# A change to a kernel

A Trainium2 kernel in Tile for eight cores. Each change is traced through the code before it is run; then its result is given, and at the end why.

## The inputs

From the reference program:

~~~python
D_MODEL = 1024
BATCH = 1
SEQ = 1024
DEPTH = 2
GRID_W = 64
CTX_LEN = 256
N_HEADS = 8
N_KV_HEADS = 2
HEAD_DIM = 64
GROUP = N_HEADS // N_KV_HEADS
ATTN_W = N_HEADS * HEAD_DIM
KV_W = N_KV_HEADS * HEAD_DIM
SHORT_W = 512
SHORT_K = 3
CONF_W = 512
CONF_K = 31
N_BRANCH = 3
Q_BLOCK = 128
ROPE_THETA = 10000.0
RMS_EPS = 1e-6
LN_EPS = 1e-5
SPLIT_SIZES = (ATTN_W, KV_W, KV_W, ATTN_W,
               SHORT_W, SHORT_W, SHORT_W, SHORT_W,
               CONF_W, CONF_W, CONF_W,
               N_BRANCH * D_MODEL)
D_IN = sum(SPLIT_SIZES)
K_LO = ATTN_W
V_HI = ATTN_W + 2 * KV_W
kernel_name = "hybrid_gqa_shortconv_conformer_dit_block"
_drawn_inputs = setup_float32
def setup_float32(seed: int = 0) -> dict:
    key = jax.random.key(0)
    ks = jax.random.split(key, 24)
    f32 = jnp.float32
    beta = (8.0 * DEPTH) ** -0.25
    def nrm(k, shape, scale):
        return jax.random.normal(k, shape, f32) * scale
    return {
        "x": nrm(ks[0], (BATCH, SEQ, D_MODEL), 1.0),
        "c": nrm(ks[1], (BATCH, D_MODEL), 1.0),
        "ctx": nrm(ks[2], (BATCH, CTX_LEN, D_MODEL), 1.0),
        "c_ctx": nrm(ks[3], (D_MODEL,), 1.0),
        "w_mod": nrm(ks[4], (DEPTH, D_MODEL, 3 * D_MODEL), D_MODEL ** -0.5),
        "b_mod": nrm(ks[5], (DEPTH, 3 * D_MODEL), 0.02),
        "w_in": nrm(ks[6], (DEPTH, D_MODEL, D_IN), D_MODEL ** -0.5),
        "q_gain": 1.0 + nrm(ks[7], (DEPTH, HEAD_DIM), 0.02),
        "k_gain": 1.0 + nrm(ks[8], (DEPTH, HEAD_DIM), 0.02),
        "w_proj_attn": nrm(ks[9], (DEPTH, ATTN_W, D_MODEL), beta * ATTN_W ** -0.5),
        "w_short_conv": nrm(ks[10], (DEPTH, SHORT_K, SHORT_W), SHORT_K ** -0.5),
        "w_proj_short": nrm(ks[11], (DEPTH, SHORT_W, D_MODEL), beta * SHORT_W ** -0.5),
        "w_conf_dw": nrm(ks[12], (DEPTH, CONF_K, CONF_W), CONF_K ** -0.5),
        "b_conf_dw": nrm(ks[13], (DEPTH, CONF_W), 0.02),
        "conf_ln_g": 1.0 + nrm(ks[14], (DEPTH, CONF_W), 0.02),
        "conf_ln_b": nrm(ks[15], (DEPTH, CONF_W), 0.02),
        "w_proj_conf": nrm(ks[16], (DEPTH, CONF_W, D_MODEL), beta * CONF_W ** -0.5),
        "b_proj_conf": nrm(ks[17], (DEPTH, D_MODEL), 0.02),
        "w_out": nrm(ks[18], (DEPTH, D_MODEL, D_MODEL), beta * D_MODEL ** -0.5),
        "post_ln_g": 1.0 + nrm(ks[19], (DEPTH, D_MODEL), 0.02),
        "post_ln_b": nrm(ks[20], (DEPTH, D_MODEL), 0.02),
    }
def setup_float32(seed=0):
    import zlib
    import numpy as np
    out = dict(_drawn_inputs(seed))
    spreads = {}
    factors = {'ctx': 8.0,
     'c_ctx': 6.027,
     'b_mod': 6.147,
     'q_gain': 8.0,
     'k_gain': 8.0,
     'b_conf_dw': 8.0,
     'conf_ln_g': 58.661,
     'conf_ln_b': 53.441,
     'b_proj_conf': 35.364}
    for name, (base, spread) in spreads.items():
        noise = np.random.default_rng([zlib.crc32(name.encode()), seed]).standard_normal(out[name].shape)
        drawn = base * np.exp(spread * noise) if base else spread * noise
        out[name] = __import__('jax').numpy.asarray(drawn.astype(out[name].dtype))
    for name, factor in factors.items():
        out[name] = (out[name] * factor).astype(out[name].dtype)
    return out
def setup_inputs():
    return {k: jnp.asarray(v).astype(jnp.bfloat16) for k, v in setup_float32(0).items()}
~~~

## The kernel

This version passes the check below. Parts that the changes do not touch are left out, as marked.

~~~python
import numpy as np
import ml_dtypes
import concourse.bass as bass
from concourse import mybir
BF = mybir.dt.bfloat16
F32 = mybir.dt.float32
I32 = mybir.dt.int32
AF = mybir.ActivationFunctionType
OP = mybir.AluOpType
AX = mybir.AxisListType
GROUPS = [list(range(8))]
ALPHA = (2.0 * 2) ** 0.25
O_Q, O_KV, O_ZA, O_SB, O_SC, O_SH, O_ZS, O_CA, O_CG, O_ZC, O_G = (
    0, 512, 768, 1280, 1792, 2304, 2816, 3328, 3840, 4352, 4864)
KA, KVV, KC, KVC, KL, KW = 0, 256, 386, 450, 482, 546
def input_shard_spec():
    r = ("core_a", "core_b", "hbm")
    return {
        "x": (None, r, None),
        "ctx": (None, r, None),
        "w_mod": (None, None, r),
        "b_mod": (None, r),
    }
C_ID, C_PERM, C_1, C_MK, C_BLK, C_M32, C_N = 0, 128, 256, 259, 263, 265, 297
def _consts():
    p = np.arange(128)
    c = np.zeros((128, C_N), np.float32)
    c[:, C_ID:C_ID + 128] = np.eye(128)
    c[p, C_PERM + (p ^ 16)] = 1.0
    for i in range(3):
        c[:, C_1 + i] = 1.0 / (512 << i)
    for i in range(4):
        c[i, C_MK + i] = -1.0
        c[64 + i, C_MK + i] = -1.0
    c[p, C_BLK + p // 64] = 0.5 / 64
    c[p, C_M32 + p % 32] = 1.0
    return c.astype(ml_dtypes.bfloat16)
def _rope():
    n = np.arange(1024)
    fr = 10000.0 ** (-np.arange(16) / 16.0)
    tab = np.zeros((8, 128, 256), np.float32)
    for f in range(128):
        d = f % 64
        pos = (n // 64) if d < 32 else (n % 64)
        ang = pos * fr[d % 16]
        sgn = -1.0 if (d % 32) < 16 else 1.0
        tab[:, f, 0:128] = np.cos(ang).reshape(8, 128)
        tab[:, f, 128:256] = (sgn * np.sin(ang)).reshape(8, 128)
    return tab
def kernel(tc, ins, outs):
    nc = tc.nc
    V, S, G, PE = nc.vector, nc.scalar, nc.gpsimd, nc.tensor
    out = outs[0]
    const_d = nc.inline_tensor(_consts(), name="kconst")
    rope_d = nc.inline_tensor(_rope(), name="krope")
    pid_s = nc.sync.partition_id()
    pid_v = nc.vector.partition_id()
    from contextlib import ExitStack
    st = ExitStack()
    with st:
        P1 = st.enter_context(tc.sbuf_pool(name="persist", bufs=1))
        W2 = st.enter_context(tc.sbuf_pool(name="work2", bufs=2))
        WP = st.enter_context(tc.sbuf_pool(name="weights", bufs=1))
        PP = st.enter_context(tc.psum_pool(name="pproj", bufs=3))
        PS = st.enter_context(tc.psum_pool(name="patt", bufs=3))
        PO = st.enter_context(tc.psum_pool(name="pacc", bufs=2))
        RING = 12 * 8192
        ring = [0, 0]
        def wtile(shape):
            n = 2 * int(np.prod(shape[1:]))
            off = ring[1] if ring[1] + n <= RING else 0
            ring[0] += 1
            ring[1] = off + n
            i = ring[0]
            return WP.tile(shape, BF, name=f"w{i}", tag=f"w{i}", offset=off)
        chain = []
        mods = []
        def wdma(out_, in_, depth=3):
            h = out_.shape[1] // 2
            for a in (0, h):
                d = nc.sync.dma_start(out=out_[:, a:a + h], in_=in_[:, a:a + h])
                if len(chain) == 6:
                    tc.add_manual_dep(d.ins, mods[0].ins.name, mybir.DependencyInfo(mybir.DependencyClass.Sync, mybir.DependencyReason.DATA), reason="modulation first")
                if len(chain) >= depth:
                    tc.add_manual_dep(d.ins, chain[-depth].ins.name, mybir.DependencyInfo(mybir.DependencyClass.Sync, mybir.DependencyReason.DATA), reason="queue depth")
                chain.append(d)
        def pproj(dt=F32, n=512):
            return PP.tile([128, n], dt, name="pp", tag="pp")
        c_rows = P1.tile([22, 128], BF, name="c_rows")
        nc.sync.dma_start(out=c_rows[0:8, :], in_=ins["c"][0].rearrange("(k p) -> k p", p=128))
        S.dma_start(out=c_rows[8:16, :], in_=ins["c_ctx"].rearrange("(k p) -> k p", p=128))
        S.dma_start(out=c_rows[16:22, :], in_=ins["b_mod"].rearrange("l (c p) -> (l c) p", p=128))
        cst = P1.tile([128, C_N], BF, name="cst")
        S.dma_start(out=cst[:], in_=const_d[:, :])
        wm0 = wtile([128, 8, 384])
        wdma(wm0[:, :, 0:384], ins["w_mod"][0].rearrange("(k p) n -> p k n", p=128))
        x_nat = P1.tile([128, 1024], BF, name="x_nat", tag="tA")
        ctx_nat = P1.tile([32, 1024], BF, name="ctx_nat", tag="tB")
        S.dma_start(out=x_nat[:], in_=ins["x"][0])
        S.dma_start(out=ctx_nat[:], in_=ins["ctx"][0])
        ident, perm = (cst[:, a:a + 128] for a in (C_ID, C_PERM))
        blk2 = cst[:, C_BLK:C_BLK + 2]
        prm = P1.tile([100, 128], BF, name="prm")
        row = 0
        R = {}
        for nm in ("q_gain", "k_gain"):
            R[nm] = row
            nc.sync.dma_start(out=prm[row:row + 2, :].rearrange("r (h d) -> r h d", h=2), in_=ins[nm][:, :].unsqueeze(1).to_broadcast([2, 2, 64]))
            row += 2
        rope = P1.tile([128, 256], F32, name="rope")
        dwr = []
        for l in range(2):
            t = P1.tile([128, 128], BF, name=f"dwr{l}")
            V.memset(t[:], 0.0)
            dwr.append(t)
        def load_params_a():
            nc.sync.dma_start(out=rope[:], in_=rope_d[bass.ds(pid_s, 1)].squeeze(0))
        def load_params_b():
            row = 4
            for nm, n in (("w_short_conv", 24), ("b_conf_dw", 8), ("conf_ln_g", 8), ("conf_ln_b", 8),
                          ("b_proj_conf", 16), ("post_ln_g", 16), ("post_ln_b", 16)):
                src = ins[nm]
                src = src.rearrange("l k (c p) -> (l k c) p", p=128) if nm == "w_short_conv" else \
                    src.rearrange("l (c p) -> (l c) p", p=128)
                nc.sync.dma_start(out=prm[row:row + n, :], in_=src)
                R[nm] = row
                row += n
        def load_dwr(l):
            w = ins["w_conf_dw"][l]
            for j in range(4):
                nm_ = 8 if j < 3 else 7
                nc.sync.dma_start(out=dwr[l][0:16 * nm_, 32 * j:32 * j + 32],
                                  in_=w[bass.ds(j, nm_, 4), :].rearrange("m (a i) -> m a i", i=32))
        def wchunk_cols(l, col, n):
            t = wtile([128, 8, n])
            wdma(t[:, :, 0:n], ins["w_in"][l].rearrange("(k p) n -> p k n", p=128)[:, :, col:col + n])
            return t
        pc = pproj(BF, 1024)
        PE.transpose(pc[:, 0:22], c_rows[:], ident[0:22, 0:22])
        cth = P1.tile([128, 16], F32, name="cth")
        S.activation(cth[:], pc[:, 0:16], AF.Tanh, scale=0.5)
        csi0 = P1.tile([128, 16], F32, name="csi0")
        V.scalar_tensor_tensor(csi0[:], cth[:], 1.0, pc[:, 0:16], OP.add, OP.mult)
        csi = P1.tile([128, 2, 16], BF, name="csi")
        V.tensor_scalar(csi[:, 0, :], csi0[:], 0.5, None, OP.mult)
        V.scalar_tensor_tensor(csi[:, 1, :], csi0[:], 0.5, csi[:, 0, :], OP.mult, OP.subtract)
        csk = P1.tile([128, 8, 4], BF, name="csk")
        V.tensor_copy(csk[:].rearrange("p k (s v) -> p s v k", s=2), csi[:].rearrange("p s (v k) -> p s v k", v=2))
        bmT = P1.tile([128, 6], F32, name="bmT")
        V.tensor_copy(bmT[:], pc[:, 16:22])
        modc = [P1.tile([128, 24, 2], F32, name=f"modc{l}") for l in range(2)]
        def mod_layer(l, wm):
            ps = pproj()
            for c in range(3):
                for k in range(8):
                    PE.matmul(ps[:, 4 * c:4 * c + 4], wm[:, k, 128 * c:128 * c + 128], csk[:, k, :], start=(k == 0), stop=(k == 7))
            pv = ps[:, 0:12].rearrange("p (c v) -> p c v", v=4)
            snd = P1.tile([128, 3, 2], F32, name=f"mod_tx{l}")
            V.tensor_tensor(snd[:], pv[:, :, 0:2], bmT[:, 3 * l:3 * l + 3].unsqueeze(2).to_broadcast([128, 3, 2]), OP.add)
            mods.append(V.tensor_tensor(snd[:], snd[:], pv[:, :, 2:4], OP.add))
            dst = modc[l][:].rearrange("p (r c) v -> p r (c v)", c=3)
            with tc.collective(replica_groups=GROUPS, shared_outs=[dst], sems=1, stream="mod") as cc:
                (rs,) = cc.sems
                inc = cc.remote_dma_broadcast_einops(dst, snd[:].rearrange("p c v -> p (c v)"), remote_sem=rs, repeat="R p c -> S p R c")
                cc.wait_inc(rs, inc, acquire=[dst])
        def mod_cols(l):
            V.tensor_scalar(modc[l][:, 8:16, :], modc[l][:, 8:16, :], 1.0, None, OP.add)
            V.tensor_scalar(modc[l][:, 16:24, :], modc[l][:, 16:24, :], 0.5, None, OP.mult)
        mod_layer(0, wm0)
        permf = P1.tile([128, 128], F32, name="permf")
        V.tensor_copy(permf[:], perm)
        qa = [P1.tile([128, 4, 160], BF, name=f"qa{g}") for g in range(2)]
        kvs = P1.tile([128, KW], BF, name="kvs")
        kvrx = P1.tile([128, 8, KW], BF, name="kvrx")
        vc = P1.tile([128, 2, 130], BF, name="vc")
        V.memset(kvs[:], 0.0)
        V.memset(kvs[64:68, 0:128], 1.0)
        V.memset(kvs[0:4, 128:256], 1.0)
        V.memset(kvs[64:68, KC:KC + 32], 1.0)
        V.memset(kvs[0:4, KC + 32:KC + 64], 1.0)
        for g in range(2):
            V.memset(qa[g][:], 0.0)
            V.memset(kvs[:, KVV + 65 * g + 64:KVV + 65 * g + 65], 2.0)
            V.memset(vc[:, :, 65 * g + 64:65 * g + 65], 2.0)
        hrx = P1.tile([128, 10, 256], BF, name="hrx")
        V.memset(hrx[:, 0, :], 0.0)
        V.memset(hrx[:, 9, :], 0.0)
        hs = P1.tile([128, 4, 64], BF, name="hs")
        V.memset(hs[:], 0.0)
        hp = P1.tile([128, 4, 224], BF, name="hp")
        V.memset(hp[:], 0.0)
        sp = P1.tile([128, 4, 164], BF, name="sp")
        xT = P1.tile([128, 8, 160], BF, name="xT", tag="xT")
        axT = P1.tile([128, 8, 160], BF, name="axT")
        for hf in range(2):
            px = pproj(BF, 1024)
            pxv = px[:, 0:640].rearrange("p (k n) -> p k n", n=160)
            for kk in range(4):
                k = 4 * hf + kk
                PE.transpose(pxv[:, kk, 0:128], x_nat[:, 128 * k:128 * k + 128], ident)
                PE.transpose(pxv[:, kk, 128:160], ctx_nat[:, 128 * k:128 * k + 128], ident[0:32, 0:32])
            V.tensor_copy(xT[:, 4 * hf:4 * hf + 4, :], pxv)
            S.activation(axT[:, 4 * hf:4 * hf + 4, :], pxv, AF.Copy, scale=ALPHA)
        prT = P1.tile([128, 100], F32, name="prT")
        shT = P1.tile([128, 24], BF, name="shT")
        hcb = P1.tile([128, 8], F32, name="hcb")
        hcg = P1.tile([128, 8], F32, name="hcg")
        def params_a():
            pd = pproj(BF, 1024)
            PE.transpose(pd[:, 0:4], prm[0:4, :], ident[0:4, 0:4])
            V.tensor_copy(prT[:, 0:4], pd[:, 0:4])
        def params_b():
            pd = pproj(BF, 1024)
            PE.transpose(pd[:, 0:100], prm[:], ident[0:100, 0:100])
            V.tensor_copy(prT[:, 4:100], pd[:, 4:100])
            a = R["w_short_conv"]
            V.tensor_scalar(shT[:], pd[:, a:a + 24], 0.5, None, OP.mult)
            V.tensor_scalar(hcb[:], prT[:, R["conf_ln_b"]:R["conf_ln_b"] + 8], 0.5, None, OP.mult)
            V.tensor_scalar(hcg[:], prT[:, R["conf_ln_g"]:R["conf_ln_g"] + 8], 0.5, None, OP.mult)
        def pcol(nm, l, i=0, n=None):
            nn = {"b_proj_conf": 8, "post_ln_g": 8, "post_ln_b": 8, "q_gain": 1, "k_gain": 1}.get(nm, 4)
            c0 = R[nm] + l * nn + i
            return prT[:, c0:c0 + (n or 1)]
        u = P1.tile([128, 8, 160], BF, name="u")
        ulo = P1.tile([128, 8, 32], BF, name="ulo")
        ah1 = P1.tile([128, 8, 128], BF, name="ah1")
        def rsqrt(h, n, dsts):
            y = W2.tile([128, n], F32, name="nw_y", tag=f"nwy{n}")
            t = W2.tile([128, n], F32, name="nw_t", tag=f"nwt{n}")
# ... lines 230 to 242 left out
        def ln_cols(zt, zq, nk, ones, cx):
# ... lines 244 to 250 left out
            mn = W2.tile([128, n], F32, name="lnm", tag=f"lnm{n}")
            V.tensor_copy(mn[:], pst[:, 0:n])
            x = W2.tile([128, n], F32, name="lnx", tag=f"lnx{n}")
            V.scalar_tensor_tensor(x[:], mn[:], 0.5, mn[:], OP.mult, OP.mult)
            V.scalar_tensor_tensor(x[:], pst[:, n:2 * n], 0.5e-5, x[:], OP.add, OP.subtract)
            yb = W2.tile([128, 2, n], BF, name="lnyb", tag=f"lnyb{n}")
# ... lines 257 to 263 left out
            ab = W2.tile([128, 2, 160], BF, name="lnab", tag="lnab")
            S.activation(ab[:, :, 0:nt], pb[:, 0:2 * nt].rearrange("p (i n) -> p i n", n=nt), AF.Copy)
            return ab
        def make_D(l):
            pd = pproj(BF, 1024)
            PE.transpose(pd[:, 0:128], dwr[l][:], ident)
            wd = P1.tile([128, 128], BF, name="wd", tag="wd")
            V.tensor_scalar(wd[:], pd[:, 0:128], 0.5, None, OP.mult)
            D = P1.tile([128, 128, 32], BF, name="D", tag="D")
            mk = cst[:, C_M32:C_M32 + 32].unsqueeze(1)
            for i in range(4):
                G.tensor_tensor(D[:, 32 * i:32 * i + 32, :], wd[:, 32 * i:32 * i + 32].unsqueeze(2).to_broadcast([128, 32, 32]),
                                mk.to_broadcast([128, 32, 32]), OP.mult)
            return D
        def make_sg(l):
            sg = P1.tile([128, 12, 128], BF, name="sg", tag="sg")
            src = shT[:, 12 * l:12 * l + 12]
            G.affine_select(out=sg[:], in_=src.unsqueeze(2).to_broadcast([128, 12, 128]),
                            pattern=[[0, 12], [-1, 128]], compare_op=OP.is_equal, fill=0.0, base=0, channel_multiplier=1)
            return sg
        params_a()
        mod_cols(0)
        uc32 = P1.tile([128, 8, 32], F32, name="uc32")
# ... lines 287 to 296 left out
        def layer(l):
# ... lines 298 to 307 left out
            def mm(ps, w, n):
                for k in range(8):
                    PE.matmul(ps, w(k), u[:, k, 0:n], start=(k == 0), stop=(k == 7))
            def proj(w, cols, n):
                ps = pproj()
                v = ps[:, 0:len(cols) * n].rearrange("p (c n) -> p c n", n=n)
                for i, c in enumerate(cols):
                    mm(v[:, i, :], (lambda k: w[:, k, 128 * c:128 * c + 128]), n)
                return v
            def norm_stat(pv, n, cx):
                nn = 160 if cx else 128
                sq = W2.tile([128, 4, 160], BF, name="sq", tag="sq", bufs=1)
                S.activation(sq[:, 0:n, 0:nn], pv, AF.Square)
                nc_ = 4 * n if cx else 2 * n
                pss = PO.tile([128, 512], F32, name="pss", tag="po")
# ... lines 323 to 326 left out
                x = W2.tile([128, 16], F32, name="ssx", tag="ssxc")
                V.tensor_scalar(x[:, 0:nc_], pss[:, 0:nc_], 0.5e-6, None, OP.add)
                y = W2.tile([128, 16], F32, name="ssy", tag="ssy")
                yhl = W2.tile([128, 2, 16], BF, name="yhl", tag="yhl")
                rsqrt(x[:, 0:nc_], nc_, [yhl[:, 0, 0:nc_], y[:, 0:nc_]])
                V.tensor_tensor(yhl[:, 1, 0:nc_], y[:, 0:nc_], yhl[:, 0, 0:nc_], OP.subtract)
                return yhl
            def norm_rope(pv, n, j0, ntot, yhl, cx, gain, sink):
                nn = 160 if cx else 128
                py = PO.tile([128, 512], F32, name="py", tag="po")
# ... lines 337 to 345 left out
                qn = W2.tile([128, n, nn], qdt, name="qn", tag="qn")
                V.scalar_tensor_tensor(qn[:], pv, gain, yv, OP.mult, OP.mult)
                return lambda: rope_stage(qn, n, ntot, sink)
            def rope_stage(qn, n, ntot, sink):
                pr = PO.tile([128, 512], F32, name="pr", tag="po")
                prv = pr[:, 0:n * 128].rearrange("p (c n) -> p c n", n=128)
                PE.matmul(prv, permf[:] if l == 0 else perm, qn[:, :, 0:128], start=True, stop=True)
                t1 = W2.tile([128, n, 128], F32, name="rt1", tag="rt", bufs=3)
                cosb = rope[:, 0:128].unsqueeze(1).to_broadcast([128, n, 128])
                sinb = rope[:, 128:256].unsqueeze(1).to_broadcast([128, n, 128])
                (V if ntot == 1 else G).tensor_tensor(t1[:], qn[:, :, 0:128], cosb, OP.mult)
                t2 = W2.tile([128, n, 128], F32, name="rt2", tag="rt", bufs=3)
                V.tensor_tensor(t2[:], prv, sinb, OP.mult)
                sink(t1, t2, qn)
# ... lines 360 to 374 left out
            def ksink(t1, t2, qn):
                V.tensor_tensor(kvs[0:64, 0:128], t1[0:64, 0, :], t2[0:64, 0, :], OP.add)
                V.tensor_tensor(kvs[64:128, 128:256], t1[64:128, 0, :], t2[64:128, 0, :], OP.add)
                for g in range(2):
                    b = slice(64 * g, 64 * g + 64)
                    V.tensor_copy(kvs[b, KC + 32 * g:KC + 32 * g + 32], qn[b, 0, 128:160])
                    if l == 0:
                        V.tensor_tensor(kvs[b, KL + 32 * g:KL + 32 * g + 32], qn[b, 0, 128:160], kvs[b, KC + 32 * g:KC + 32 * g + 32], OP.subtract)
            qraw = P1.tile([128, 4, 160], F32, name="qraw")
            def q_proj(h):
                ps = pproj()
                v = ps[:, 0:2 * nt].rearrange("p (c n) -> p c n", n=nt)
                for i in range(2):
                    j = 2 * h + i
                    for k in range(8):
                        for g in range(2):
                            PE.matmul(v[64 * g:64 * g + 64, i, :], w_q[:, k, 256 * g + 64 * j:256 * g + 64 * j + 64], u[:, k, 0:nt], start=(k == 0), stop=(k == 7))
                S.activation(qraw[:, 2 * h:2 * h + 2, 0:nt], v, AF.Copy)
            def qsink(j0):
                def f(t1, t2, qn):
                    jj = slice(j0, j0 + 2)
                    V.tensor_tensor(qa[0][0:64, jj, 0:128], t1[0:64], t2[0:64], OP.add)
                    G.tensor_tensor(qa[1][64:128, jj, 0:128], t1[64:128], t2[64:128], OP.add)
                    if l == 0:
                        V.tensor_copy(qa[0][0:64, jj, 128:160], qn[0:64, :, 128:160])
                        G.tensor_copy(qa[1][64:128, jj, 128:160], qn[64:128, :, 128:160])
                return f
            kraw = P1.tile([128, 1, 160], F32, name="kraw")
            S.activation(kraw[:], kv_, AF.Copy)
# ... lines 404 to 406 left out
            kr()
            with tc.collective(replica_groups=GROUPS, shared_outs=[kvrx[:, :, 0:kw]], sems=1, stream="kv") as cc:
                (rs,) = cc.sems
                inc = cc.remote_dma_broadcast_einops(kvrx[:, :, 0:kw], kvs[:, 0:kw], remote_sem=rs, repeat="R p c -> S p R c")
                cc.wait_inc(rs, inc, acquire=[kvrx[:, :, 0:kw]])
            if last:
                zn, agb = pend.pop()
# ... lines 414 to 421 left out
            def conf_g(h):
                pg = proj(w_cg, [2 * h, 2 * h + 1], nt)
                tg = W2.tile([128, 2, 160], BF, name="tg", tag="ev", bufs=6)
                S.activation(tg[:, :, 0:nt], pg, AF.Tanh, scale=0.5)
                tgs[h] = tg
            def conf_a(h):
                tg = tgs[h]
                pa = proj(w_ca, [2 * h, 2 * h + 1], nt)
                V.scalar_tensor_tensor(hp[:, 2 * h:2 * h + 2, 15:143], tg[:, :, 0:128], 1.0, pa[:, :, 0:128], OP.add, OP.mult)
                if l == 0:
                    V.scalar_tensor_tensor(hp[:, 2 * h:2 * h + 2, 173:205], tg[:, :, 128:160], 1.0, pa[:, :, 128:160], OP.add, OP.mult)
# ... lines 433 to 440 left out
            W = {}
            def short_a(h):
                if h == 0:
                    W["sc"] = wchunk_cols(l, O_SC, 512)
                pg = proj(W["sc"], [2 * h, 2 * h + 1], nt)
                tg = W2.tile([128, 2, 160], BF, name="tg2", tag="tg2")
                S.activation(tg[:, :, 0:nt], pg, AF.Copy)
                W["tg", h] = tg
            def short_b(h):
                if h == 0:
                    W["sh"] = wchunk_cols(l, O_SH, 512)
                pa = proj(W["sh"], [2 * h, 2 * h + 1], nt)
                tg = W["tg", h]
                V.tensor_tensor(sp[:, 2 * h:2 * h + 2, 1:129], tg[:, :, 0:128], pa[:, :, 0:128], OP.mult)
                if l == 0:
                    V.tensor_tensor(sp[:, 2 * h:2 * h + 2, 131:163], tg[:, :, 128:160], pa[:, :, 128:160], OP.mult)
            hdst = hrx[:, 1:9, :]
            def halo_send():
# ... lines 459 to 462 left out
                if l == 0:
# ... lines 464 to 466 left out
                    G.tensor_copy(hs[:, :, 63:64], sp[:, :, 131:132])
                with tc.collective(replica_groups=GROUPS, shared_outs=[hdst], sems=1, stream="halo") as cc:
                    (rs,) = cc.sems
                    inc = cc.remote_dma_broadcast_einops(hdst, hs[:].rearrange("p c e -> p (c e)"), remote_sem=rs, repeat="R p c -> S p R c")
                    cc.wait_inc(rs, inc, acquire=[hdst])
                if l == 0:
                    params_b()
# ... lines 474 to 479 left out
            gt = P1.tile([128, 24, 160], BF, name="gt", tag="gt")
            def gate_unit(q, h):
                if h == 0:
                    W["g", q] = wchunk_cols(l, O_G + 512 * q, 512)
                pg = proj(W["g", q], [2 * h, 2 * h + 1], nt)
                S.activation(gt[:, 4 * q + 2 * h:4 * q + 2 * h + 2, 0:nt], pg, AF.Tanh, scale=0.5)
            def silu_unit(col, name, h):
                if h == 0:
                    W[name] = wchunk_cols(l, col, 512)
                    W[name + "t"] = P1.tile([128, 4, 160], BF, name=name, tag=name)
                t = W[name + "t"]
                pz = proj(W[name], [2 * h, 2 * h + 1], nt)
                th = W2.tile([128, 2, 160], BF, name="th", tag="ev", bufs=6)
                S.activation(th[:, :, 0:nt], pz, AF.Tanh, scale=0.5)
                V.scalar_tensor_tensor(t[:, 2 * h:2 * h + 2, 0:nt], th[:, :, 0:nt], 1.0, pz, OP.add, OP.mult)
            nv = 190 if l == 0 else 128
            hw = nv + 28
            H = [P1.tile([128, 4, 218], BF, name=f"H{q}") for q in range(4)]
            hc2 = P1.tile([128, 4, 160], BF, name="hc2")
            hq = P1.tile([128, 4, 160], BF, name="hq")
# ... lines 500 to 515 left out
            def conv_unit(c):
                Dv = W["D"][:].rearrange("p (m c q) i -> p m c q i", m=8, q=4)
                pcv = pproj()
                for m_ in range(8):
                    for q in range(4):
                        PE.matmul(pcv[32 * q:32 * q + 32, 0:nv], Dv[:, m_, c, q, :], H[q][:, c, 4 * m_:4 * m_ + nv], start=(m_ == 0), stop=(m_ == 7), tile_position=(0, 32 * q))
                b_ = pcol("b_conf_dw", l, c)
                V.tensor_scalar(hc2[:, c, 0:128], pcv[:, 0:128], b_, None, OP.add)
                if l == 0:
                    V.tensor_scalar(hc2[:, c, 128:160], pcv[:, 158:190], b_, None, OP.add)
                V.tensor_tensor(hq[:, c, 0:nt], hc2[:, c, 0:nt], hc2[:, c, 0:nt], OP.mult)
            def conf_ln():
# ... lines 528 to 531 left out
                s1 = P1.tile([128, 4, 160], BF, name="s1", tag="s1")
                for c in range(4):
                    th = W2.tile([128, 160], BF, name="thc", tag="thc")
                    S.activation(th[:, 0:nt], hn[:, c, 0:nt], AF.Tanh, scale=hcg[:, 4 * l + c:4 * l + c + 1], bias=hcb[:, 4 * l + c:4 * l + c + 1])
                    yy = W2.tile([128, 160], BF, name="yyc", tag="yyc")
# ... lines 537 to 539 left out
            yb = P1.tile([128, 4, 160], BF, name="yb")
            yc = P1.tile([128, 4, 160], BF, name="yc")
            ya = P1.tile([128, 4, 160], BF, name="ya")
            def yc_unit():
                V.scalar_tensor_tensor(yc[:, :, 0:nt], W["s1"][:, :, 0:nt], 0.25, W["szct"][:, :, 0:nt], OP.mult, OP.mult)
            def sb_unit(h):
                if h == 0:
                    W["sb"] = wchunk_cols(l, O_SB, 512)
                pb = proj(W["sb"], [2 * h, 2 * h + 1], nt)
                ss = W["szst"]
                V.tensor_tensor(ss[:, 2 * h:2 * h + 2, 0:nt], pb, ss[:, 2 * h:2 * h + 2, 0:nt], OP.mult)
            nv2 = 162 if l == 0 else 128
            def short_conv(h):
                ss = W["szst"]
                pcv = pproj()
                pv = pcv[:, 0:2 * nv2].rearrange("p (c n) -> p c n", n=nv2)
                for i in range(2):
                    c = 2 * h + i
                    for k in range(3):
                        PE.matmul(pv[:, i, :], W["sg"][:, 4 * k + c, :], sp[:, c, k:k + nv2], start=(k == 0), stop=(k == 2))
                V.tensor_tensor(yb[:, 2 * h:2 * h + 2, 0:128], pv[:, :, 0:128], ss[:, 2 * h:2 * h + 2, 0:128], OP.mult)
                if l == 0:
                    V.tensor_tensor(yb[:, 2 * h:2 * h + 2, 128:160], pv[:, :, 130:162], ss[:, 2 * h:2 * h + 2, 128:160], OP.mult)
            wos = []
            def load_wo():
                for h in range(2):
                    wo = wtile([128, 8, 512])
                    wdma(wo[:], ins["w_out"][l].rearrange("(k p) n -> p k n", p=128)[:, :, 512 * h:512 * h + 512])
                    wos.append(wo)
            def gate_wo():
                gr = P1.tile([128, 2, 512], BF, name="gr", tag="tA")
                gbf = P1.tile([128, 8], BF, name="gbf")
                V.tensor_copy(gbf[:].unsqueeze(2), modc[1][:, 16:24, 0:1])
                for h in range(2):
                    pg = pproj()
                    for i in range(4):
                        PE.matmul(pg[:, 128 * i:128 * i + 128], gbf[:, 4 * h + i:4 * h + i + 1].to_broadcast([128, 128]), ident, start=True, stop=True)
                    S.activation(gr[:, h, :], pg[:], AF.Copy)
                W["gr"] = gr
            def gate_wo_piece(i):
                h, k = i // 4, 2 * (i % 4)
                w_ = wos[h][:, k:k + 2, :]
                V.tensor_tensor(w_, w_, W["gr"][:, h, :].unsqueeze(1).to_broadcast([128, 2, 512]), OP.mult)
            def U(f, *a):
                return lambda: f(*a)
            def seq(*fs):
                def run():
                    for f in fs:
                        f()
                return run
            fill = [U(short_a, 0), U(short_b, 0), U(short_a, 1), seq(U(short_b, 1), halo_send)]
            fill += [U(gate_unit, q, h) for q in range(6) for h in range(2)][:9]
# ... lines 592 to 601 left out
            def fl(n=1):
                for _ in range(n):
                    if fill:
                        fill.pop(0)()
            vcc = W2.tile([128, 8, 32], BF, name="vcc", tag="vcc", bufs=1)
# ... lines 607 to 612 left out
            mx = W2.tile([128, 8, 3], F32, name="mx", tag="mx")
            for j in range(4):
                for q in range(2):
                    for g in range(2):
                        lo = 64 * g
                        ps = PS.tile([128, 512], F32, name="ps", tag="ps")
# ... lines 619 to 622 left out
            for jp in range(2):
                for g in range(2):
                    lo = 64 * g
                    ps = PS.tile([128, 512], F32, name="ps", tag="ps")
                    for i in range(2):
                        PE.matmul(ps[:, 256 * i:256 * i + 256].rearrange("p (a b) -> p a b", b=32), qa[g][lo:lo + 64, 2 * jp + i, 0:128],
                                  kvrx[lo:lo + 64, :, KC + 32 * g:KC + 32 * g + 32], start=True, stop=True)
                    V.tensor_reduce(mx[:, 4 * g + 2 * jp:4 * g + 2 * jp + 2, 2:3].squeeze(2), ps[:].rearrange("p (i b) -> p i b", i=2), AX.X, OP.max)
                fl()
            m = W2.tile([128, 8], BF, name="m", tag="m")
            V.tensor_reduce(m[:], mx[:], AX.X, OP.max)
            if l == 0:
                mc = W2.tile([32, 8], BF, name="mc", tag="mc")
                for jp in range(2):
                    for g in range(2):
                        lo = 64 * g
                        ps = PS.tile([128, 512], F32, name="ps", tag="ps")
                        for i in range(2):
                            PE.matmul(ps[0:32, 256 * i:256 * i + 256].rearrange("p (a b) -> p a b", b=32), qa[g][lo:lo + 64, 2 * jp + i, 128:160],
                                      kvrx[lo:lo + 64, :, KC + 32 * g:KC + 32 * g + 32], start=True, stop=True)
                        V.tensor_reduce(mc[:, 4 * g + 2 * jp:4 * g + 2 * jp + 2], ps[0:32, :].rearrange("p (i b) -> p i b", i=2), AX.X, OP.max)
                    fl()
            for g in range(2):
                a0 = 64 - 64 * g
                pm = pproj()
                PE.matmul(pm[a0:a0 + 4, 0:128], m[:, 4 * g:4 * g + 4], ident, start=True, stop=True)
                mk = cst[a0:a0 + 4, C_MK:C_MK + 4].unsqueeze(2)
                V.tensor_tensor(qa[g][a0:a0 + 4, :, 0:128], pm[a0:a0 + 4, 0:128].unsqueeze(1).to_broadcast([4, 4, 128]),
                                mk.to_broadcast([4, 4, 128]), OP.mult)
                if l == 0:
                    pm = pproj()
                    PE.matmul(pm[a0:a0 + 4, 0:32], mc[:, 4 * g:4 * g + 4], ident[0:32, 0:32], start=True, stop=True)
                    V.tensor_tensor(qa[g][a0:a0 + 4, :, 128:160], pm[a0:a0 + 4, 0:32].unsqueeze(1).to_broadcast([4, 4, 32]),
                                    mk.to_broadcast([4, 4, 32]), OP.mult)
            fl(len(fill))
            fill += fill2
            pog = [PO.tile([128, 512], F32, name="po", tag="po") for g in range(2)]
            steps = [(r, g) for r in range(10) for g in range(2)]
            pts = {}
            def score(r, g):
                ps = PS.tile([128, 512], F32, name="ps", tag="ps")
                if r < 8:
                    PE.matmul(ps[:].rearrange("p (a b) -> p a b", b=128), kvrx[:, r, 128 * g:128 * g + 128], qa[g][:, :, 0:128], start=True, stop=True)
                else:
                    for i in range(4):
                        PE.matmul(ps[32 * i:32 * i + 32, :].rearrange("p (a b) -> p a b", b=128), kvrx[:, 4 * (r - 8) + i, KC + 32 * g:KC + 32 * g + 32], qa[g][:, :, 0:128], start=True, stop=(l == 1), tile_position=(0, 32 * i))
                    if l == 0:
                        for i in range(4):
                            PE.matmul(ps[32 * i:32 * i + 32, :].rearrange("p (a b) -> p a b", b=128), kvrx[:, 4 * (r - 8) + i, KL + 32 * g:KL + 32 * g + 32], qa[g][:, :, 0:128], start=False, stop=True, tile_position=(0, 32 * i))
                pt = W2.tile([128, 512], BF, name="pt", tag="pt", bufs=4)
                S.activation(pt[:], ps[:], AF.Exp, scale=0.125)
                pts[r, g] = pt
            def pvmm(r, g):
                pt = pts.pop((r, g))
                rhs = kvrx[:, r, KVV + 65 * g:KVV + 65 * g + 65] if r < 8 else vc[:, r - 8, 65 * g:65 * g + 65]
                for j in range(4):
                    PE.matmul(pog[g][:, 65 * j:65 * j + 65], pt[:, 128 * j:128 * j + 128], rhs, start=(r == 0 and j == 0), stop=(r == 9), skip_group_check=True)
            for i, s_ in enumerate(steps):
                score(*s_)
                if i >= 2:
                    pvmm(*steps[i - 2])
                    fl()
            if l == 0:
                ptc = []
                for t in range(2):
                    ps = PS.tile([128, 512], F32, name="ps", tag="ps")
                    for g in range(2):
                        for hl in range(2):
                            for i in range(4):
                                c0 = (KC, KL)[hl] + 32 * g
                                PE.matmul(ps[32 * i:32 * i + 32, 128 * g:128 * g + 128].rearrange("p (a b) -> p a b", b=32), kvrx[:, 4 * t + i, c0:c0 + 32], qa[g][:, :, 128:160], start=(hl == 0), stop=(hl == 1), tile_position=(0, 32 * i))
                    pt = W2.tile([128, 512], BF, name="pt", tag="pt", bufs=4)
                    S.activation(pt[:, 0:256], ps[:, 0:256], AF.Exp, scale=0.125)
                    ptc.append(pt)
            pvmm(*steps[-2])
            pvmm(*steps[-1])
            oN = P1.tile([128, 8, 64], BF, name="oN")
            for g in range(2):
                pv = pog[g][:, 0:260].rearrange("p (j d) -> p j d", d=65)
                rec = W2.tile([128, 4], F32, name="rec", tag="rec")
                V.reciprocal(rec[:].unsqueeze(2), pv[:, :, 64:65])
                V.tensor_tensor(oN[:, 4 * g:4 * g + 4, :], pv[:, :, 0:64], rec[:].unsqueeze(2).to_broadcast([128, 4, 64]), OP.mult)
            pT = PO.tile([128, 1024], BF, name="pT", tag="po")
            pTv = pT[:, 0:640].rearrange("p (k n) -> p k n", n=160)
            for j in range(4):
                PE.transpose(pTv[:, j, 0:128], oN[:, 2 * j:2 * j + 2, :].rearrange("p a b -> p (a b)"), ident)
            if l == 0:
                oNc = P1.tile([32, 8, 64], BF, name="oNc")
                for g in range(2):
                    poc = PO.tile([128, 512], F32, name="po", tag="po")
                    for t in range(2):
                        for j in range(4):
                            PE.matmul(poc[0:32, 65 * j:65 * j + 65], ptc[t][:, 128 * g + 32 * j:128 * g + 32 * j + 32], vc[:, t, 65 * g:65 * g + 65], start=(t == 0 and j == 0), stop=(t == 1), skip_group_check=True)
                    pv = poc[0:32, 0:260].rearrange("p (j d) -> p j d", d=65)
                    rec = W2.tile([128, 4], F32, name="rec", tag="rec")
                    V.reciprocal(rec[0:32].unsqueeze(2), pv[:, :, 64:65])
                    V.tensor_tensor(oNc[:, 4 * g:4 * g + 4, :], pv[:, :, 0:64], rec[0:32].unsqueeze(2).to_broadcast([32, 4, 64]), OP.mult)
                pT2 = PO.tile([128, 1024], BF, name="pT2", tag="po")
                for j in range(4):
                    PE.transpose(pT2[:, 32 * j:32 * j + 32], oNc[:, 2 * j:2 * j + 2, :].rearrange("p a b -> p (a b)"), ident[0:32, 0:32])
            fl(len(fill))
            sa = W["szat"]
            V.tensor_tensor(ya[:, :, 0:128], pTv[:, :, 0:128], sa[:, :, 0:128], OP.mult)
            if l == 0:
                V.tensor_tensor(ya[:, :, 128:160], pT2[:, 0:128].rearrange("p (k n) -> p k n", n=32), sa[:, :, 128:160], OP.mult)
            fill += fill3
            fl(len(fill))
            wps = wtile([128, 4, 1024])
            wdma(wps[:], ins["w_proj_short"][l].rearrange("(k p) n -> p k n", p=128))
            wpc = wtile([128, 4, 1024])
            wdma(wpc[:], ins["w_proj_conf"][l].rearrange("(k p) n -> p k n", p=128))
            wpa = wtile([128, 4, 1024])
            wdma(wpa[:], ins["w_proj_attn"][l].rearrange("(k p) n -> p k n", p=128))
            if not last:
                load_wo()
            mg = P1.tile([128, 8, 160], BF, name="mg")
            def br(b, w, yv, d0):
                pb = pproj()
                v = pb[:, 0:2 * nt].rearrange("p (c n) -> p c n", n=nt)
                for i in range(2):
                    for k in range(4):
                        PE.matmul(v[:, i, :], w[:, k, 128 * (d0 + i):128 * (d0 + i) + 128], yv[:, k, 0:nt], start=(k == 0), stop=(k == 3))
                mt = W2.tile([128, 2, 160], BF, name="mt", tag="ev", bufs=6)
                g_ = gt[:, 8 * b + d0:8 * b + d0 + 2, 0:nt]
                if b == 2:
                    cb = W2.tile([128, 2, 160], BF, name="cb", tag="ev", bufs=6)
                    for i in range(2):
                        S.activation(cb[:, i, 0:nt], v[:, i, :], AF.Identity, bias=pcol("b_proj_conf", l, d0 + i))
                    V.scalar_tensor_tensor(mt[:, :, 0:nt], g_, 1.0, cb[:, :, 0:nt], OP.add, OP.mult)
                else:
                    V.scalar_tensor_tensor(mt[:, :, 0:nt], g_, 1.0, v, OP.add, OP.mult)
                return mt
            for d0 in range(0, 8, 2):
                m1 = br(1, wps, yb, d0)
                m2 = br(2, wpc, yc, d0)
                V.tensor_tensor(mg[:, d0:d0 + 2, 0:nt], m1[:, :, 0:nt], m2[:, :, 0:nt], OP.add)
            for d0 in range(0, 8, 2):
                m0 = br(0, wpa, ya, d0)
                V.tensor_tensor(mg[:, d0:d0 + 2, 0:nt], mg[:, d0:d0 + 2, 0:nt], m0[:, :, 0:nt], OP.add)
            if not last:
                mod_cols(1)
                AB = P1.tile([128, 4, 8], F32, name="AB")
                for v_ in range(2):
                    V.tensor_tensor(AB[:, 2 * v_, :], modc[1][:, 8:16, v_], pcol("post_ln_g", 0, 0, 8), OP.mult)
                    V.tensor_tensor(AB[:, 2 * v_ + 1, :], modc[1][:, 8:16, v_], pcol("post_ln_b", 0, 0, 8), OP.mult)
                    V.tensor_tensor(AB[:, 2 * v_ + 1, :], AB[:, 2 * v_ + 1, :], modc[1][:, 0:8, v_], OP.add)
                agb = P1.tile([128, 2, 8], F32, name="agb")
                V.tensor_scalar(agb[:, 0, :], pcol("post_ln_g", 0, 0, 8), ALPHA, None, OP.mult)
                V.tensor_scalar(agb[:, 1, :], pcol("post_ln_b", 0, 0, 8), ALPHA, None, OP.mult)
                z = P1.tile([128, 8, 160], BF, name="z")
                zq = P1.tile([128, 8, 160], BF, name="zq", tag="xT")
                for d0 in range(0, 8, 2):
                    po = pproj()
                    v = po[:, 0:2 * nt].rearrange("p (c n) -> p c n", n=nt)
                    for i in range(2):
                        d = d0 + i
                        for k in range(8):
                            PE.matmul(v[:, i, :], wos[d // 4][:, k, 128 * (d % 4):128 * (d % 4) + 128], mg[:, k, 0:nt], start=(k == 0), stop=(k == 7))
                    for i in range(2):
                        d = d0 + i
                        V.scalar_tensor_tensor(z[:, d, 0:128], v[:, i, 0:128], modc[0][:, 16 + d, 0:1], axT[:, d, 0:128], OP.mult, OP.add)
                        V.scalar_tensor_tensor(z[:, d, 128:160], v[:, i, 128:160], modc[0][:, 16 + d, 1:2], axT[:, d, 128:160], OP.mult, OP.add)
                    S.activation(zq[:, d0:d0 + 2, :], z[:, d0:d0 + 2, :], AF.Square)
                ab = ln_cols(z, zq, 8, (cst[:, C_1 + 1:C_1 + 2], cst[:, C_1 + 2:C_1 + 3]), True)
                zn = z
                for k in range(0, 8, 4):
                    V.tensor_tensor(zn[:, k:k + 4, :], z[:, k:k + 4, :], ab[:, 0:1, :].to_broadcast([128, 4, nt]), OP.mult)
                    V.tensor_tensor(zn[:, k:k + 4, :], zn[:, k:k + 4, :], ab[:, 1:2, :].to_broadcast([128, 4, nt]), OP.subtract)
                    for d in range(k, k + 4):
                        if d % 4 < 3:
                            S.activation(u[:, d, 0:128], zn[:, d, 0:128], AF.Identity, scale=AB[:, 0, d:d + 1], bias=AB[:, 1, d:d + 1])
                        else:
                            V.tensor_scalar(u[:, d, 0:128], zn[:, d, 0:128], AB[:, 0, d:d + 1], AB[:, 1, d:d + 1], OP.mult, OP.add)
                    V.tensor_tensor(u[:, k:k + 4, 128:160], zn[:, k:k + 4, 128:160], AB[:, 2, k:k + 4].unsqueeze(2).to_broadcast([128, 4, 32]), OP.mult)
                    V.tensor_tensor(u[:, k:k + 4, 128:160], u[:, k:k + 4, 128:160], AB[:, 3, k:k + 4].unsqueeze(2).to_broadcast([128, 4, 32]), OP.add)
                pend.append((zn, agb))
            else:
                gb = P1.tile([128, 2, 1024], BF, name="gb", tag="D")
                S.dma_start(out=gb[:, 0, :], in_=ins["post_ln_g"][1:2, :].to_broadcast([128, 1024]))
                S.dma_start(out=gb[:, 1, :], in_=ins["post_ln_b"][1:2, :].to_broadcast([128, 1024]))
                bst = P1.tile([128, 2, 6], F32, name="bst")
                pos = []
                for h in range(2):
                    po = PO.tile([128, 512], F32, name="po", tag="po")
                    for i in range(4):
                        PE.matmul(po[:, 128 * i:128 * i + 128], ah1[:, 4 * h + i, :], ident, start=(i == 0), stop=False, skip_group_check=True)
                    for k in range(8):
                        PE.matmul(po[:], mg[:, k, 0:128], wos[h][:, k, :], start=False, stop=(k == 7), skip_group_check=True)
                    V.bn_stats(bst[:, h, :], po[:])
                    pos.append(po)
                fo = P1.tile([128, 2, 512], BF, name="fo", tag="tB")
                fr = WP.tile([128, 2, 8, 512], BF, name="fr", tag="fr", offset=0)
                ftb = P1.tile([128, 2, 512], F32, name="ftb", tag="gt")
                with tc.manual_schedule(engines={mybir.EngineType.DVE}):
                    mv = P1.tile([128, 2], F32, name="mv")
                    V.bn_aggr(mv[:], bst[:].rearrange("p a b -> p (a b)"))
                    x = P1.tile([128, 1], F32, name="fx")
                    V.tensor_scalar(x[:], mv[:, 1:2], 0.5, 0.5e-5, OP.mult, OP.add)
                    V.scalar_tensor_tensor(ftb[:, 0, :], pos[0][:], mv[:, 0:1], gb[:, 0, 0:512], OP.subtract, OP.mult)
                    y = P1.tile([128, 1], F32, name="fy")
                    rsqrt(x[:], 1, [y[:]])
                    V.scalar_tensor_tensor(fo[:, 0, :], ftb[:, 0, :], y[:], gb[:, 1, 0:512], OP.mult, OP.add)
                    V.scalar_tensor_tensor(ftb[:, 1, :], pos[1][:], mv[:, 0:1], gb[:, 0, 512:1024], OP.subtract, OP.mult)
                    V.scalar_tensor_tensor(fo[:, 1, :], ftb[:, 1, :], y[:], gb[:, 1, 512:1024], OP.mult, OP.add)
                for h in range(2):
                    with tc.collective(replica_groups=GROUPS, shared_outs=[fr[:, h, :, :]], sems=1, stream=f"fin{h}") as cc:
                        (rs,) = cc.sems
                        inc = cc.remote_dma_broadcast_einops(fr[:, h, :, :], fo[:, h, :], remote_sem=rs, repeat="R p c -> S p R c")
                        cc.wait_inc(rs, inc, acquire=[fr[:, h, :, :]])
                for h in range(2):
                    (nc.sync if h == 0 else S).dma_start(out=out[0].rearrange("(r p) f -> p r f", p=128)[:, :, 512 * h:512 * h + 512], in_=fr[:, h, :, :])
        layer(0)
        layer(1)
~~~

## The check

Each version is built for the chip and then run in the instruction-level simulator with its race detector on. The run must end, and the outputs must be finite and agree with the reference within bounds. A version can fail by a data race, a semaphore race, a deadlock, NaN or inf, wrong values, a read of memory that it has not written, or a refusal by the build. The simulator fills memory that was never written with NaN and refuses most reads of bytes that still belong to an earlier tile. Tile gives a tile its slot at its first write; tiles of one tag take their slots in the order in which the code first writes them, while other ready work may be reordered; a deadlock over slots is found when the kernel is built.

## Change 1, to the kernel above

~~~diff
--- before.py
+++ after.py
@@ -2,6 +2,8 @@
 import ml_dtypes
 import concourse.bass as bass
 from concourse import mybir
+from concourse.replica_groups import get_dma_mask_from_physical, logical_to_physical_core_id
+from concourse.libnrt import PhysicalAddress
 BF = mybir.dt.bfloat16
 F32 = mybir.dt.float32
 I32 = mybir.dt.int32
@@ -824,11 +826,20 @@
                     V.scalar_tensor_tensor(fo[:, 0, :], ftb[:, 0, :], y[:], gb[:, 1, 0:512], OP.mult, OP.add)
                     V.scalar_tensor_tensor(ftb[:, 1, :], pos[1][:], mv[:, 0:1], gb[:, 0, 512:1024], OP.subtract, OP.mult)
                     V.scalar_tensor_tensor(fo[:, 1, :], ftb[:, 1, :], y[:], gb[:, 1, 512:1024], OP.mult, OP.add)
-                for h in range(2):
-                    with tc.collective(replica_groups=GROUPS, shared_outs=[fr[:, h, :, :]], sems=1, stream=f"fin{h}") as cc:
-                        (rs,) = cc.sems
-                        inc = cc.remote_dma_broadcast_einops(fr[:, h, :, :], fo[:, h, :], remote_sem=rs, repeat="R p c -> S p R c")
-                        cc.wait_inc(rs, inc, acquire=[fr[:, h, :, :]])
+                G.memset(fr[:].rearrange("p h r c -> p (h r c)").bitcast(F32), 0.0)
+                with tc.collective(replica_groups=GROUPS, shared_outs=[fr[:]], sems=2, stream="fin") as cc:
+                    for arm in tc.SwitchCoreId([mybir.EngineType.Pool]):
+                        me = arm.logical % 8
+                        def phys(r):
+                            return logical_to_physical_core_id(arm.logical - me + r, arm.node_id_4, trn_type="TRN2")
+                        to = PhysicalAddress.from_phys(phys(0))
+                        for h in range(2):
+                            cc.remote_dma(fr[:, h, me, :], fo[:, h, :], remote_sem=cc.sems[h], pid=to.pnc, routing_id=to.rid,
+                                          dma_engine_mask=get_dma_mask_from_physical(phys(me), phys(0)))
+                        if me == 0:
+                            n = sum(get_dma_mask_from_physical(phys(r), phys(0)).bit_count() for r in range(8))
+                            for h in range(2):
+                                cc.wait_inc(cc.sems[h], n, acquire=[fr[:, h, :, :]])
                 for h in range(2):
                     (nc.sync if h == 0 else S).dma_start(out=out[0].rearrange("(r p) f -> p r f", p=128)[:, :, 512 * h:512 * h + 512], in_=fr[:, h, :, :])
         layer(0)
~~~

### Trace

1. The diff by hunk. Hunk 1 adds three imported names: `get_dma_mask_from_physical`, `logical_to_physical_core_id` and `PhysicalAddress`. Hunk 2 removes two collectives (`fin0`, `fin1`, `sems=1` each, with `replica_groups=GROUPS`), each with a broadcast and a `wait_inc`. It adds a Pool memset of all of `fr`. It also adds one collective on stream `fin` with two semaphores and no `replica_groups`, a switch on the core id for Pool, two `remote_dma` per arm, and two waits in the arm with `me == 0`. The buffers are `fr` (tag `fr`, offset 0), `fo` (tag `tB`) and the destination `out`. No PSUM tile is touched.

2. Imports. Each new name is used once or more: `logical_to_physical_core_id` in `phys`, `PhysicalAddress` for `to`, and the mask function for the engine mask and for `n`. Their bodies are not shown, so their argument forms cannot be tested here. Nothing printed contradicts them.

3. Is the memset legal? `fr` is `[128, 2, 8, 512]` in BF, which is 8192 elements or 16384 bytes per partition. The view `p (h r c)` is contiguous, and the bitcast gives 4096 fp32 elements. The start is offset 0 of the pool, and the operand is SBUF, so the Trainium skill's SBUF page, which asks for a start at a multiple of the element size, is met if the pool starts at a multiple of 4. GpSimd has an SBUF write port. All 128 partitions begin at partition 0. The value 0.0 is the same bits in both dtypes. The operand stands.

4. Does the memset hit live weights? `fr` lies on bytes 0 to 16383 of the ring that `wtile` walks. Tile gives `fr` its slot at its first write, which is now the memset, so the memset waits for the release of the overlapping weight tiles. Those tiles are read only by matmuls. `fo` comes from `pos`, whose matmuls read `wos`, and none of them reads `fr`. No chain leads back to the memset, so no cycle over slots forms. The size of `fr` is unchanged.

5. Can a peer's write arrive in core 0's `fr` before core 0's memset? The collective names `shared_outs=[fr[:]]`, as the removed ones named their halves. A collective has ready signals that its peers wait for, and the memset is an earlier access to the same bytes by the same tile. A ready signal that depends on `fr` follows the memset. The uncertain point is the absent `replica_groups`: no printed line shows which group the handshake takes without it. The printed code therefore gives no definite unordered pair, and it does not fully close the question either.

6. Semaphore arithmetic on core 0. With `me = 0`, the core sends two halves to itself, into `fr[:, 0, 0, :]` and `fr[:, 1, 0, :]`. With `me = 3`, it sends to `fr[:, 0, 3, :]` and `fr[:, 1, 3, :]` of the core addressed by `phys(0)`. With `me = 7` the slot is 7. Each half has its own semaphore, `cc.sems[h]`. The expected count is `n = sum(... .bit_count() for r in range(8))`, with the same mask call `(phys(r), phys(0))` that sender `r` uses as `(phys(me), phys(0))`. If each engine of a mask posts one increment, eight senders add up to `n` exactly. The Trainium skill's DMA page has a semaphore count the engines that finish independently, and only the full count means landed. Here the wait takes the full sum, and the two halves cannot fill each other's count.

7. Could a core hang? Only the arm with `me == 0` waits, and all eight cores send to it. Cores 1 to 7 wait for nothing and receive nothing in this collective, so no wait there goes unmet. The base `arm.logical - me` is 0 for logical cores 0 to 7, so all agree on the receiver. No deadlock appears.

8. Source side. `fo[:, h, :]` is `[128, 512]` BF, and the destination `fr[:, h, me, :]` is `[128, 512]` BF, so shapes match. `fo` is written on DVE before the collective is traced. Nothing writes `fo` afterwards, and its other tenant of `tB`, `ctx_nat`, is long past.

9. The removed waits. Before, every core had `cc.wait_inc(rs, inc, acquire=[fr[:, h, :, :]])` for h = 0 and 1, and each core's `fr` held all eight slices. Now the acquire exists on core 0 only. What do the output DMAs read elsewhere? The unchanged line is `out[0].rearrange("(r p) f -> p r f", p=128)[:, :, 512 * h:512 * h + 512], in_=fr[:, h, :, :]`, and it runs on every core.

10. By hand on core 0: after both waits `fr[:, 0, r, :]` holds core r's first 512 columns for r = 0..7, so rows 128r..128r+127 of `out` are right in columns 0..511, and h = 1 fills 512..1023. On core 3: the memset leaves 0.0 in all of `fr`, and no `remote_dma` in any arm has core 3 as destination, since `to` is always `phys(0)`. Its own slice is sent away and is not stored locally. Core 3 writes 1024 rows of zeros. Cores 1, 2 and 4 to 7 do the same.

11. Are those reads uninitialized? The memset covers 16384 of 16384 bytes per partition, so the reads find finite zeros. That rules out NaN and an unwritten read on the seven cores, and leaves values that differ from a layer-normalized result nearly everywhere.

12. Does it matter? The earlier version built the full result on every core, with a broadcast to all eight, and each core stored all of `out`. The kernel prints a spec for input sharding and none for outputs, so each core's `out` stands for the whole answer. The check says that the outputs must agree with the reference. If only core 0's copy were compared, the version could pass, and the deliberate memset fits that reading. No printed line says so.

13. Weighing. The zeros on cores 1 to 7 are certain on every schedule. The missing `replica_groups` is only a possible fault of ordering or of the build. Space, slots, counts and operand rules close. The expected failure is finite wrong output on the seven cores that no longer receive, with a real remaining chance that only core 0's copy is compared.

Verdict before the run: it gives wrong values (chance of passing: 40 in 100).

### Result

The version passed the check.

## Why change 1 passed

A near version read memory that it had not written, or went out of bounds:

~~~text
concourse.bass_interp.WorkerFailure: Worker process crashed during simulation: 2 (exit code 1)
Worker 2 raised RuntimeError: Attempt to read data for sbuf tensor fr_3663 (id: 322) accessed memory that's potentially conflicting with
- w38_2901 (line 77, id: 252)
~~~

From that version to this one:

~~~diff
--- before.py
+++ after.py
@@ -827,4 +827,5 @@
                     V.scalar_tensor_tensor(ftb[:, 1, :], pos[1][:], mv[:, 0:1], gb[:, 0, 512:1024], OP.subtract, OP.mult)
                     V.scalar_tensor_tensor(fo[:, 1, :], ftb[:, 1, :], y[:], gb[:, 1, 512:1024], OP.mult, OP.add)
+                G.memset(fr[:].rearrange("p h r c -> p (h r c)").bitcast(F32), 0.0)
                 with tc.collective(replica_groups=GROUPS, shared_outs=[fr[:]], sems=2, stream="fin") as cc:
                     for arm in tc.SwitchCoreId([mybir.EngineType.Pool]):
~~~

The easiest place to break is the pair of output DMAs, which every core runs with `in_=fr[:, h, :, :]`. Every `remote_dma` has destination `phys(0)`, so on cores 1 to 7 nothing remote ever writes `fr`. It sits at `offset=0` of the ring that `wtile` hands out.

The near version differs only by the absent `G.memset(fr[:]...)`. Its message names the reader's buffer `fr_3663` and the older tile `w38_2901`, seen on worker 2 (likely core 1). The message does not name the instruction, but the output DMAs are the only printed readers of `fr`. The memset writes all 16384 bytes per partition on every core, so those reads find `fr`'s own zeros. The rule comes from the check: most reads of bytes that still belong to an earlier tile are refused.

On core 0, `shared_outs=[fr[:]]` makes the collective follow the memset. Each half has its own semaphore, and `n` sums the mask bits of all eight senders. `wait_inc` executes nothing itself: core 0's output DMAs wait for `n`, and the join pads the other arms, so no core hangs.

Cores 1 to 7 still store zeros to their `out`. The pass implies that those copies do not decide the comparison; likely core 0's does. Nothing here was run on a chip.

The trace in hindsight. Steps 12 and 13 went wrong: "each core's `out` stands for the whole answer" was taken from the lack of a printed output spec. Step 12 said "No printed line says so" only of the other reading, that core 0's copy alone is compared; the verdict rested on its own reading, which no printed line says either. The printed code pointed the other way: sends, count and acquire were all aimed at `phys(0)`, with zeros supplied for cores that receive nothing. It does not state which copy is compared, so that point needed the checker's rule.

Step 1 and step 5 are false about `replica_groups`: the diff prints `tc.collective(replica_groups=GROUPS, shared_outs=[fr[:]], sems=2, stream="fin")`. The second suspicion in step 13 falls with it; the passing version has no such gap.

Step 7's "Only the arm with `me == 0` waits" takes a declared count for a wait that executes, and its "Cores 1 to 7 wait for nothing" skips the join, after which their output DMAs depend on a padded count. Step 4 names only the readers of the weight tiles, and the slot order still holds. Step 11 was right, and it names the line that decided the near version.

To carry over. When a broadcast to all cores becomes a gather to one, check that the other cores still write locally every byte that their unchanged code reads, and settle which core's output is compared before calling their values wrong.
